# A change to a kernel

A Trainium2 kernel in Tile. Each change is traced through the code before it is run; then its result is given, and at the end why.

## The inputs

From the reference program:

~~~python
D_MODEL = 1024
BATCH = 1
SEQ = 256
DEPTH = 2
D_FF = 2816
NORM_EPS = 1e-5
CONV_W = 3
HEAD_SIZE = 64
N_HEADS = D_MODEL // HEAD_SIZE
D_DECAY_LORA = 64
D_AAA_LORA = 64
D_MV_LORA = 32
D_GATE_LORA = 160
GN_EPS = 64e-5
N_MIX = 6
N_CONV = (DEPTH + 1) // 2
N_RWKV = DEPTH // 2
N_VRES = max(N_RWKV - 1, 0)
kernel_name = "hybrid_shortconv_rwkv7_macaron"
_drawn_inputs = setup_inputs
def setup_inputs(seed: int = 0) -> dict:
    key = jax.random.key(seed)
    ks = iter(jax.random.split(key, 40))
    nrm = lambda shape, scale: jax.random.normal(next(ks), shape, jnp.float32) * scale
    uni = lambda shape, lo, hi: jax.random.uniform(next(ks), shape, jnp.float32, lo, hi)
    D, F, H, N = D_MODEL, D_FF, N_HEADS, HEAD_SIZE
    R = N_RWKV
    return {
        "x": nrm((BATCH, SEQ, D), 1.0),
        "norm_g": 1.0 + nrm((DEPTH, 3, D), 0.02),
        "final_g": 1.0 + nrm((D,), 0.02),
        "ffn_w_gu": nrm((DEPTH, 2, D, 2 * F), D ** -0.5),
        "ffn_w_d": nrm((DEPTH, 2, F, D), F ** -0.5),
        "conv_w_in": nrm((N_CONV, D, 3 * D), D ** -0.5),
        "conv_w": nrm((N_CONV, CONV_W, D), CONV_W ** -0.5),
        "conv_w_out": nrm((N_CONV, D, D), D ** -0.5),
        "rwkv_mu": uni((R, N_MIX, D), 0.0, 1.0),
        "rwkv_w_rkv": nrm((R, 3, D, D), D ** -0.5),
        "rwkv_w0": uni((R, D), -5.0, 1.0),
        "rwkv_w1": nrm((R, D, D_DECAY_LORA), D ** -0.5),
        "rwkv_w2": nrm((R, D_DECAY_LORA, D), 0.1 * D_DECAY_LORA ** -0.5),
        "rwkv_a0": nrm((R, D), 0.1),
        "rwkv_a1": nrm((R, D, D_AAA_LORA), D ** -0.5),
        "rwkv_a2": nrm((R, D_AAA_LORA, D), 0.1 * D_AAA_LORA ** -0.5),
        "rwkv_g1": nrm((R, D, D_GATE_LORA), D ** -0.5),
        "rwkv_g2": nrm((R, D_GATE_LORA, D), D_GATE_LORA ** -0.5),
        "rwkv_k_k": 0.85 + nrm((R, D), 0.02),
        "rwkv_k_a": 1.0 + nrm((R, D), 0.02),
        "rwkv_r_k": nrm((R, H, N), 0.1),
        "rwkv_ln_w": 1.0 + nrm((R, D), 0.02),
        "rwkv_ln_b": nrm((R, D), 0.02),
        "rwkv_w_o": nrm((R, D, D), D ** -0.5),
        "rwkv_v0": 1.0 + nrm((N_VRES, D), 0.1),
        "rwkv_v1": nrm((N_VRES, D, D_MV_LORA), D ** -0.5),
        "rwkv_v2": nrm((N_VRES, D_MV_LORA, D), 0.1 * D_MV_LORA ** -0.5),
    }
def setup_inputs(seed=0):
    import zlib
    import numpy as np
    out = dict(_drawn_inputs(seed))
    spreads = {}
    factors = {'final_g': 21.532,
     'rwkv_w1': 8.0,
     'rwkv_w2': 8.0,
     'rwkv_a0': 2.925,
     'rwkv_a1': 4.096,
     'rwkv_a2': 3.281,
     'rwkv_k_k': 200.0,
     'rwkv_k_a': 6.442,
     'rwkv_ln_w': 58.918,
     'rwkv_ln_b': 61.254}
    for name, (base, spread) in spreads.items():
        noise = np.random.default_rng([zlib.crc32(name.encode()), seed]).standard_normal(out[name].shape)
        drawn = base * np.exp(spread * noise) if base else spread * noise
        out[name] = __import__('jax').numpy.asarray(drawn.astype(out[name].dtype))
    for name, factor in factors.items():
        out[name] = (out[name] * factor).astype(out[name].dtype)
    return out
~~~

## The kernel

This version passes the check below. Parts that the changes do not touch are left out, as marked.

~~~python
from collections import deque
from contextlib import ExitStack, contextmanager, nullcontext
from types import SimpleNamespace
import concourse.bass as bass
import concourse.tile as tile
from concourse import mybir
from concourse._compat import with_exitstack
from concourse.masks import make_identity
F32 = mybir.dt.float32
F32R = mybir.dt.float32r
AF = mybir.ActivationFunctionType
ALU = mybir.AluOpType
AX = mybir.AxisListType
T = 256
D = 1024
F = 2816
H = 16
KT = D // 128
FT = F // 128
KAPPA = 0.6065306597126334
class Trunk:
    def __init__(self, ctx, tc, bufs):
        self.tc, self.nc = tc, tc.nc
        nc = tc.nc
        self.const = ctx.enter_context(tc.tile_pool(name="const", bufs=1))
        self.rwp = ctx.enter_context(tc.tile_pool(name="rwp", bufs=1))
        self.front = ctx.enter_context(tc.tile_pool(name="front", bufs=1))
        self.dram = ctx.enter_context(tc.tile_pool(name="dram", bufs=1, space=bass.MemoryType.DRAM))
        self.parts, self.to_part, self.to_split, self.to_store = {}, deque(), deque(), deque()
        self.trp = ctx.enter_context(tc.tile_pool(name="trp", bufs=2, space=bass.MemoryType.PSUM))
        self.turn = False
        self.raw_bufs, self.hi_bufs, self.lo_bufs = bufs
        self.fixed = self.const.tile([128, 1298], F32, name="fixed")
# ... lines 34 to 36 left out
        self.x = self.const.tile([128, 2, D], F32, name="x")
        self.nhalf = self.fixed_cols(8)
        nc.gpsimd.memset(self.nhalf, -0.5)
    def load(self, dst, src):
        return self.tc.keep_in_program_order(self.nc.sync.dma_start(dst, src))
    def mm(self, out, lhsT, rhs):
        self.tc.keep_in_program_order(self.nc.tensor.matmul(out, lhsT, rhs, start=True, stop=True))
    def tp(self, out, in_):
        self.tc.keep_in_program_order(self.nc.tensor.transpose(out=out, in_=in_, identity=self.ident))
    def fixed_cols(self, n):
        c0 = self.fixed_used
        self.fixed_used += n
        return self.fixed[:, c0:c0 + n]
    @contextmanager
    def wide_weights(self):
        with self.tc.tile_pool(name="wp", bufs=1, reuse_waits="tile") as self.wp:
            yield
    @contextmanager
    def banks(self, **bufs):
        with self.tc.tile_pool(name="ps", bufs=1, space=bass.MemoryType.PSUM, reuse_waits="tile") as ps:
            self.ps, self.bank_bufs = ps, bufs
            self.mm_tags = deque(bufs)
            yield
    def bank(self, tag, name=None):
        if tag in ("pair0", "pair1"):
            return self.pair[:, int(tag[-1])]
        return self.ps.tile([128, 512], F32, tag=tag, name=name or tag, bufs=self.bank_bufs[tag])
    def mm_bank(self, name):
        self.mm_tags.rotate(-1)
        return self.bank(self.mm_tags[-1], name)
    def tr_bank(self, name):
        return self.trp.tile([128, 512], F32, tag="tr", name=name, bufs=2)
    def weights(self, src, shape, name, between=()):
        nc = self.nc
        raw = self.wp.tile(shape, F32, tag="raw", name="raw_" + name, bufs=self.raw_bufs)
        hi = self.wp.tile(shape, F32R, tag="whi", name="hi_" + name, bufs=self.hi_bufs)
        lo = self.wp.tile(shape, F32R, tag="wlo", name="lo_" + name, bufs=self.lo_bufs)
        n = shape[1] // (len(between) + 1)
        for i in range(len(between) + 1):
# ... lines 76 to 81 left out
            if i < len(between):
                between[i]()
            nc.scalar.copy(hi[:, ks], raw[:, ks])
            nc.vector.tensor_tensor(lo[:, ks], raw[:, ks], hi[:, ks].bitcast(F32), ALU.subtract)
        return hi, lo
    def product(self, out, xh, xl, wh, wl, start, stop, keep=lambda z: z):
        mm = self.nc.tensor.matmul
        keep(mm(out, xh, wh, start=start, stop=False))
        keep(mm(out, xh, wl, start=False, stop=False))
        keep(mm(out, xl, wh, start=False, stop=stop))
    def split(self, hi, lo, src, keep=lambda z: z):
        keep(self.nc.scalar.copy(hi, src))
        keep(self.nc.vector.tensor_tensor(lo, src, hi.bitcast(F32), ALU.subtract))
    def wide(self, shape, name, tag="xg", bufs=3):
        return self.front.tile(shape, F32, name=name, tag=tag, bufs=bufs)
    def bcast_row(self, row, name):
        g = self.wide([128, D], name, "g", 1)
        for h in range(2):
            hs = slice(h * 512, h * 512 + 512)
            self.load(g[:, hs], row[hs].partition_broadcast(128))
        return g
    def halves(self, t):
        nc, pool = self.nc, self.front
        junk = self.wide([128, D], "junk")
        ss = pool.tile([128, 3], F32, name="ss", tag="ss", bufs=2)
        used = []
        def half(h, c0=0, n=512):
            hs = slice(h * 512 + c0, h * 512 + c0 + n)
            i = len(used)
            used.append(nc.scalar.activation(junk[:, hs], self.x[:, t, hs], AF.Square, accum_out=ss[:, i:i + 1]))
        def rstd():
            ms = pool.tile([128, 2], F32, name="ms", tag="ms", bufs=2)
            if len(used) == 3:
                nc.vector.tensor_tensor(ss[:, 0:1], ss[:, 0:1], ss[:, 1:2], ALU.add)
            n = len(used) - 1
            nc.vector.tensor_scalar(ms[:, 0:1], ss[:, 0:1], 1.0 / D, 1e-5, op0=ALU.mult, op1=ALU.add)
            nc.vector.scalar_tensor_tensor(ms[:, 1:2], ss[:, n:n + 1], 1.0 / D, ms[:, 0:1], ALU.mult, ALU.add)
            rs = pool.tile([128, 1], F32, name="rs", tag="rs", bufs=4)
            self.last_rs = nc.gpsimd.tensor_tensor(rs, ms[:, 1:2], self.nhalf[:, 0:1], ALU.pow)
            return rs
        return half, rstd
    def norm_T(self, g, first=None):
        nc = self.nc
        xh = self.front.tile([128, KT, T], F32R, name="xh")
        xl = self.front.tile([128, KT, T], F32R, name="xl")
        rstd, now = [], {}
        def step(t, h, c0=0, n=512):
# ... lines 129 to 131 left out
            def post():
                pt = self.tr_bank(f"xT{t}{h}")
                for j in range(4):
                    self.tp(pt[:, j * 128:(j + 1) * 128], self.x[:, t, h * 512 + j * 128:h * 512 + (j + 1) * 128])
# ... lines 136 to 168 left out
    def norm_rows(self):
        nc = self.nc
        now, xn = {}, {}
        after = SimpleNamespace(first=None, late=deque())
        after.ready = [self.narrow(("k", 0, i), "k") for i in range(3)]
        def turn(t):
            out = []
            for h in range(2):
                out.append(self.tr_bank("hT"))
                for j in range(4):
                    nc.tensor.transpose(out=out[h][:, j * 128:(j + 1) * 128],
                                        in_=xn[t][:, h * 512 + j * 128:h * 512 + (j + 1) * 128], identity=self.ident)
            return out
# ... lines 182 to 194 left out
        after.turn = turn
# ... lines 196 to 236 left out
    def ffn_weights(self, w_gu, c=0, kh=0, between=()):
        between = between or (lambda: None,) * (c + kh == 1)
        wv = w_gu.rearrange("(k p) f -> p k f", p=128)
        return self.weights(tuple(wv[:, 4 * kh:4 * kh + 4, u * F + c * 256:u * F + c * 256 + 256] for u in range(2)),
                            [128, 4, 2, 256], "gu", between)
    def conv_weights(self, w_in, c=0, kh=0):
        between = (lambda: None,) * (c + kh == 1)
        wv = w_in.rearrange("(k p) f -> p k f", p=128)[:, 4 * kh:4 * kh + 4]
        if c < 4:
            return self.weights(tuple(wv[:, :, u * D + c * 256:u * D + c * 256 + 256] for u in (1, 2)),
                                [128, 4, 2, 256], "ci", between)
        return self.weights(wv[:, :, c * 512 - 4 * 512:c * 512 - 3 * 512], [128, 4, 512], "ci")
    def inner_part(self, normed, ps, ws, t, ks, keep):
        wh, wl = (z.rearrange("p k u f -> p k (u f)") if len(z.shape) == 4 else z for z in ws)
        ts = slice(t * 128, t * 128 + 128)
        for k in ks:
            self.product(ps, normed.xh[:, k, ts], normed.xl[:, k, ts], wh[:, k % 4], wl[:, k % 4],
                         k == 0, k == KT - 1, keep)
    def inner(self, normed, name, weights, c):
        ps = [self.mm_bank(f"{name}{t}") for t in range(2)]
# ... lines 257 to 267 left out
    def ffn(self, normed, w_gu, w_d, follow, beside=True, first=0):
        nc, tc = self.nc, self.tc
        with tc.tile_pool(name="ffn", bufs=1, side="right", reuse_waits="tile") as pool, \
                (nullcontext() if normed.ps else self.banks(mm=6)):
            rstd = normed.rstd
            ah = pool.tile([128, FT, T], F32R, name="ah")
            al = pool.tile([128, FT, T], F32R, name="al")
            if normed.ps:
                normed.ready.extend(self.ffn_weights(w_gu, 1, kh) for kh in range(2))
            for c in range(FT // 2):
                if beside and c >= first:
                    self.part_some(1 + c % 2)
                ps = (normed.ps if normed.ps and c == 0 else
                      self.inner(normed, "gu", lambda c, kh: self.ffn_weights(w_gu, c, kh), c))
                pt = self.tr_bank("aT").rearrange("p (j t) -> p j t", j=2)
                for t in range(2):
                    s = pool.tile([128, 256], F32, name="s", tag="s", bufs=2)
# ... lines 285 to 287 left out
                    a = pool.tile([128, 256], F32, name="a", tag="a", bufs=2)
# ... lines 289 to 296 left out
    def conv(self, normed, w_in, cw, w_out, follow):
        nc, tc = self.nc, self.tc
        with tc.tile_pool(name="conv", bufs=1, reuse_waits="tile") as pool, self.banks(mm=6):
            rstd = normed.rstd
            uh = pool.tile([128, KT, T], F32R, name="uh")
            ul = pool.tile([128, KT, T], F32R, name="ul")
            cT = pool.tile([128, KT, T], F32, name="cT")
            project = lambda c: self.inner(normed, "ci", lambda c, kh: self.conv_weights(w_in, c, kh), c)
            for c in range(4):
                self.part_some(1 + c % 2)
                ps = project(c)
                pt = self.tr_bank("zT").rearrange("p (j t) -> p j t", j=2)
                for t in range(2):
                    s = pool.tile([128, 256], F32, name="s", tag="s", bufs=2)
                    nc.scalar.activation(s, ps[t][:, 0:256], AF.Copy, scale=rstd[t])
                    z = pool.tile([128, 256], F32, name="z", tag="z", bufs=2)
# ... lines 313 to 323 left out
            for c in range(2):
                self.part_some(1)
                ps = project(4 + c)
                b = pool.tile([128, 2, 512], F32, name="b", tag="b", bufs=2)
                for t in range(2):
                    nc.scalar.activation(b[:, t], ps[t], AF.Copy, scale=rstd[t])
                for i in range(2):
                    pt = self.tr_bank("bT").rearrange("p (j t) -> p j t", j=2)
                    for t in range(2):
                        for j in range(2):
# ... lines 334 to 337 left out
                    u = pool.tile([128, 2, T], F32, name="u", tag="u", bufs=2)
                    nc.vector.tensor_tensor(u, pt, cT[:, ks], ALU.mult)
                    self.split(uh[:, ks], ul[:, ks], u)
            step, out = follow()
            self.project_out(uh, ul, KT, w_out, 1.0, [1, 1, 2], step, out)
        return out
    def channel_vectors(self, rows, src_list):
        nc = self.nc
        v = self.wide([rows, 128], "cvec")
        r0 = 0
        for src in src_list:
            s = src.rearrange("m (k p) -> (m k) p", p=128)
            self.load(v[r0:r0 + s.shape[0]], s)
            r0 += s.shape[0]
        pt = self.tr_bank("cvT")
        nc.tensor.transpose(out=pt[:, :rows], in_=v, identity=self.ident[:rows, :rows])
        vT = self.fixed_cols(rows)
        nc.vector.tensor_copy(vT, pt[:, :rows])
        return vT
    def wkv_constants(self):
        nc = self.nc
        sel = nc.gpsimd.affine_select
        def tri(op):
            m = self.fixed_cols(64)
            nc.gpsimd.memset(m, 1.0)
            for e in range(2):
                r = slice(64 * e, 64 * e + 64)
                sel(out=m[r], in_=m[r], pattern=[[1, 64]], base=0, channel_multiplier=-1, compare_op=op, fill=0.0)
            return m
        self.masks = self.fixed[:, self.fixed_used:self.fixed_used + 128]
        self.strict = tri(ALU.is_gt)
        self.incl = tri(ALU.is_ge)
        self.eye = self.fixed_cols(64)
        nc.gpsimd.tensor_tensor(self.eye, self.incl, self.strict, ALU.subtract)
        self.lev = {}
        for l in (1, 2, 4, 8, 16):
            self.lev[l] = m = self.fixed_cols(64)
            nc.gpsimd.memset(m, 0.0)
            for e in range(2):
                r = slice(64 * e, 64 * e + 64)
                me = m[r]
                v = me.rearrange("p (b h r) -> p b h r", h=2, r=l)[:, :, 0]
                nc.gpsimd.memset(v, 1.0)
                nb = 32 // l
                sel(out=v, in_=v, pattern=[[-2 * l, nb], [0, l]], base=-l, channel_multiplier=1,
                    compare_op=ALU.is_ge, fill=0.0)
                sel(out=v, in_=v, pattern=[[2 * l, nb], [0, l]], base=2 * l - 1, channel_multiplier=-1,
                    compare_op=ALU.is_ge, fill=0.0)
                sel(out=me, in_=me, pattern=[[-1, 64]], base=0, channel_multiplier=1,
                    compare_op=ALU.not_equal, fill=1.0)
        self.cum = self.fixed_cols(128)
        nc.gpsimd.memset(self.cum, 0.0)
        for e in range(2):
            r = slice(64 * e, 64 * e + 64)
            nc.gpsimd.tensor_copy(self.cum[r, r], self.incl[r])
        pt = self.tr_bank("count")
        ones = self.fixed_cols(8)
        nc.gpsimd.memset(ones, 1.0)
        nc.tensor.matmul(pt[:, 0:8], self.cum, ones, start=True, stop=True)
        self.decay = self.fixed_cols(8)
        for i, (m, a) in enumerate(((-KAPPA / 2, 0.0), (KAPPA / 2, 0.0), (-KAPPA / 2, KAPPA / 2))):
            nc.vector.tensor_scalar(self.decay[:, i:i + 1], pt[:, i:i + 1], m, a, op0=ALU.mult, op1=ALU.add)
    def wkv_static(self, pool):
        nc = self.nc
        self.xfix, self.p32 = [], []
        for i in range(2):
            xfix = pool.tile([128, 4, 2, 64], F32, name=f"xfix{i}")
            p32 = pool.tile([128, 4, 64], F32, name=f"p32{i}")
            for z in (xfix[:, :, 0], xfix[:, :, 1], p32):
                nc.gpsimd.tensor_copy(z, self.eye.unsqueeze(1).broadcast_to([128, 4, 64]))
            self.xfix.append(xfix)
            self.p32.append(p32)
    @staticmethod
    def tokens(z, c, e):
        return z[64 * c:64 * c + 64].rearrange("p (q e j) -> p q e j", e=2, j=64)[:, :, e]
    def wkv_inverse(self, pool, u, par, duo):
        nc = self.nc
        x1, p32 = self.xfix[par], self.p32[par]
        all4 = lambda m: m.unsqueeze(1).broadcast_to([128, 4, 64])
        by2 = lambda z: z.rearrange("p (c q) m -> p c q m", c=2)
        src = duo.rearrange("p c (q i m) -> p c q i m", q=2, i=2)
        def ready(l):
            old = by2(x1[:, :, 1]) if l == 1 else src[:, :, :, 1]
            xr = pool.tile([128, 4, 2, 64], F32, name=f"xr{par}", bufs=1) if l > 1 else x1
            def rest():
                if l > 1:
                    n = 2 if l < 32 else 1
                    nc.scalar.copy(xr.rearrange("p (c q) i m -> p c q i m", c=2)[:, :, :, 0:n], src[:, :, :, 0:n])
            if l < 32:
                pb = pool.tile([128, 4, 64], F32, name=f"pb{par}", bufs=1)
                nc.vector.transpose(by2(pb), old)
                rest()
                nc.vector.tensor_tensor(pb, pb, all4(self.lev[l]), ALU.mult)
            else:
                pb = p32
                for e in range(2):
                    lo, hi = slice(64 * e, 64 * e + 32), slice(64 * e + 32, 64 * e + 64)
                    nc.vector.transpose(by2(pb)[hi, :, :, 0:32], old[lo, :, :, 32:64])
                rest()
            return pb, xr
        pb, xr = ready(1)
        yield
        for l in (1, 2, 4, 8, 16, 32):
            n = 2 if l < 32 else 1
            for q in range(2):
                for c in range(2):
                    for e in range(2):
                        re, out = slice(64 * e, 64 * e + 64), slice(64 * (e ^ c), 64 * (e ^ c) + 64)
                        i = 2 * c + q
                        self.mm(src[out, c, q, 0:n], pb[re, i], xr[re, i, 0:n])
            yield
            if l < 32:
                pb, xr = ready(2 * l)
            else:
                u["tt"] = pool.tile([128, 2, 2, 64], F32, name="tt", bufs=2)
                nc.scalar.copy(u["tt"], src[:, :, :, 0])
            yield
    def wkv_chunk(self, pool, u, c, first, nxt, y):
        nc = self.nc
        ar, bkt, br, tt, hvu, pc = u["ar"], u["bkt"], u["br"], u["tt"], u["hvu"][c], u["pc"][:, :, c]
        if first:
            for e in range(2):
                nc.gpsimd.memset(hvu[64 * e:64 * e + 64, :, e], 0.0)
        ps = self.bank("ch").rearrange("p (i q m) -> p i q m", i=4, q=2)
        both = [(p, e, slice(64 * e, 64 * e + 64), slice(64 - 64 * e, 128 - 64 * e)) for p in range(2) for e in range(2)]
        halves = both[0:2]
        for p, e, re, ro in both:
            self.mm(ps[re, 0, p], ar[:, c, p, e, 0], hvu[:, p, e])
        for p, e, re, ro in both:
            self.mm(ps[ro, 2, p], ar[:, c, p, e, 1], hvu[:, p, e])
        yield
        rc = pool.tile([128, 2, 64], F32, name="rc", bufs=1)
        nc.scalar.copy(rc, ps[:, 0])
        yield
        for p, e, re, ro in both:
            self.mm(ps[re, 1, p], tt[re, c, p], rc[re, p])
        keeps = nxt is not None and not first
        for _, e, re, ro in halves if keeps else ():
            self.tc.keep_in_program_order(nc.tensor.matmul(ps[re, 3], self.eye[re], hvu[re, :, e], start=True, stop=False))
        yield
        for _, e, re, ro in halves:
            (nc.vector.tensor_copy, nc.scalar.copy)[e](hvu[re, :, e], ps[re, 1])
        for _, e, re, ro in halves:
            nc.scalar.copy(self.tokens(y, c, e), ps[ro, 2])
        yield
        if nxt is not None:
            for p, e, re, ro in both:
                self.tc.keep_in_program_order(nc.tensor.matmul(ps[re, 3, p], bkt[:, c, p, e], hvu[:, p, e],
                                                               start=not keeps, stop=not keeps or p == 1))
        for p, e, re, ro in both:
            self.mm(ps[ro, 0, p], br[re, c, p], hvu[re, p, e])
        yield
        if nxt is not None:
            for _, e, re, ro in halves:
                nc.vector.tensor_tensor(nxt[re, :, e], ps[re, 3], pc[re].unsqueeze(2).broadcast_to([64, 2, 64]), ALU.mult)
        for _, e, re, ro in halves:
            yv = self.tokens(y, c, e)
            nc.vector.tensor_tensor(yv, ps[ro, 0], yv, ALU.add)
        yield
    def part_later(self, key, src):
        self.to_part.append((key, src))
    def part_some(self, n):
        nc = self.nc
        while self.to_store:
            key, hl = self.to_store.popleft()
            self.parts[key] = self.dram.tile([128, 2, 512], F32, name="parts_%d" % len(self.parts))
            self.load(self.parts[key], hl)
        while self.to_split:
            key, hl = self.to_split.popleft()
            hi, lo = hl[:, 0].bitcast(F32R), hl[:, 1]
            nc.scalar.copy(hi, lo)
            nc.vector.tensor_tensor(lo.bitcast(F32R), lo, hi.bitcast(F32), ALU.subtract)
            self.to_store.append((key, hl))
        for _ in range(min(n, len(self.to_part))):
            key, src = self.to_part.popleft()
            hl = self.part_tile("hl_p")
            raw = hl[:, 1]
            self.load(raw.rearrange("p (k n) -> p k n", k=2) if len(src.shape) == 3 else raw, src)
            self.to_split.append((key, hl))
    def part_tile(self, name):
        return self.rwp.tile([128, 2, 512], F32, tag="hl", name=name, bufs=8)
    def narrow(self, key, name):
        hl = self.part_tile("hl_" + name)
        self.load(hl, self.parts[key])
        return hl[:, 0].bitcast(F32R), hl[:, 1].bitcast(F32R)
    def mixed_lora(self, mu, w1, a1):
        nc = self.nc
        out = []
        for k0 in range(0, KT, 4):
            w = self.part_tile("wa1")[:, 0].rearrange("p (k n) -> p k n", k=4)
            for i, src in enumerate((w1, a1)):
                self.load(w[:, :, 64 * i:64 * i + 64],
                          src[k0 * 128:k0 * 128 + 512].rearrange("(k p) n -> p k n", p=128))
            both = self.part_tile("wboth").rearrange("p i (k n) -> p i k n", k=4)
            prev, here = both[:, 0], both[:, 1]
            for i in range(2):
                for k in range(4):
                    cs = slice(64 * i, 64 * i + 64)
                    nc.gpsimd.tensor_scalar(prev[:, k, cs], w[:, k, cs], mu[:, 3 + i, k0 + k:k0 + k + 1], None,
                                            op0=ALU.mult)
            nc.gpsimd.tensor_tensor(here, w, prev, ALU.subtract)
            out.append((here, prev))
        return out
    def rwkv(self, normed, g, mu, wa1, prm, follow, w_gu, ctx):
        nc, tc = self.nc, self.tc
        while self.to_part or self.to_split or self.to_store:
            self.part_some(2)
        with tc.tile_pool(name="rwkv", bufs=1, side="right", reuse_waits="tile") as cp:
            xs = {n: [cp.tile([128, KT, T], F32R, name=f"x{n}{p}") for p in "hl"] for n in "rv"}
            xs["k"] = [self.front.tile([128, KT, T], F32R, name="x" + p) for p in "hl"]
            gT = cp.tile([128, 2, T], F32, name="gT")
            g2 = self.wide([128, D], "g2a", "g", 1), cp.tile([128, 256], F32, name="g2b")
            rows = {}
            def row_tile(q, *names):
                tl = self.wide([128, len(names), 256], "rows")
                for i, n in enumerate(names):
                    self.load(tl[:, i], prm[n][q * 256:q * 256 + 256].partition_broadcast(128))
                    rows[q, n] = tl[:, i]
            def row_loads():
                row_tile(0, "k_k", "k_a", "r_k")
                row_tile(0, "ln_w", "ln_b")
                self.load(g2[0], prm["g2"][0:128])
                for j in range(4):
                    self.load(g2[1][32 * j:32 * j + 32], prm["g2"][128:160, 256 * j:256 * j + 256])
            lora = []
            for n in "wa":
                lT = cp.tile([65, T], F32, name=n + "T")
                o = cp.tile([65, D], F32, name=n + "2")
                lora.append((lT, o))
            krv = {}
            def project(q, n, bank, keep=lambda z: z):
                xh, xl = xs[n]
                at = {}
                def run(k0, ws):
                    if k0 == 0:
                        at["ps"] = self.bank(bank).rearrange("p (t n) -> p t n", t=2)
                    (wh, wl), = ([z.rearrange("p (k n) -> p k n", k=2) for z in w] for w in ws)
                    for t in range(2):
                        if t == 1:
                            yield
                        ts = slice(t * 128, t * 128 + 128)
                        for k in range(k0, k0 + 2):
                            self.product(at["ps"][:, t], xh[:, k, ts], xl[:, k, ts], wh[:, k - k0], wl[:, k - k0],
                                         k == 0 and t == 0, k == KT - 1 and t == 1, keep)
                    if k0 == KT - 2:
                        krv[q, n] = cp.tile([128, 2, 256], F32, name="p" + n, bufs=3 if n == "v" else 2)
                        nc.scalar.copy(krv[q, n], at["ps"])
                    yield
                return [([(n, q, k0 // 2)], lambda ws, k0=k0: run(k0, ws))
                        for k0 in range(0, KT, 2)]
            with tc.tile_pool(name="rwkvA", bufs=1, reuse_waits="tile") as pool, self.banks(mm=6):
                P = [p for q in (1, 2, 3) for n in "krv" for p in project(q, n, "pj", self.tc.keep_in_program_order)]
                loaded = {}
                def ahead():
                    for i in range(4):
                        loaded[i] = [self.narrow(P[i][0][0], "n")]
                self.rwkv_inputs(pool, normed, g, mu, wa1, prm, xs, lora, gT, project, row_loads, ahead)
                with tc.issue_after(self.last_rs.ins):
                    self.wkv_static(cp)
            first = []
            def first_weights():
                for kh in range(2):
                    parts = [cp.tile([128, 4, 2, 256], F32, name=f"w{kh}{p}", tag=f"x{'rv'[kh]}{p}") for p in "hl"]
                    first.append([z.bitcast(F32R) for z in parts])
                    for k in (0, 2):
                        for u in range(2):
                            yield ("gu", 4 * kh + k, u), [z[:, k:k + 2, u] for z in parts]
            ctx.enter_context(self.banks(ch=1, fin=1, pj=2))
            self.pair = self.ps.tile([128, 2, 512], F32, name="pair", bufs=1)
            with tc.tile_pool(name="rwkvB", bufs=1, reuse_waits="tile") as pool:
                out = self.rwkv_heads(pool, prm, krv, lora, gT, g2, rows, row_tile, P, loaded, follow,
                                      first_weights(), first)
        return out
    def rwkv_inputs(self, pool, normed, g, mu, wa1, prm, xs, lora, gT, project, row_loads, ahead):
        nc = self.nc
        hT = pool.tile([128, KT, T + 1], F32, name="hT")
        nc.gpsimd.memset(hT[:, :, 0:1], 0.0)
        for lT, _ in lora:
            nc.gpsimd.memset(lT[64:65], 1.0)
        wa = self.mm_bank("wa")
        keep = self.tc.keep_in_program_order
        h0 = hT[:, :, 1:T + 1]
        xx = pool.tile([128, KT, T], F32, name="xx")
        def here(t, banks):
            for h, pt in enumerate(banks):
                for j in range(4):
                    k, out = 4 * h + j, slice(1 + t * 128, 129 + t * 128)
                    if h + t < 2:
                        nc.scalar.activation(hT[:, k, out], pt[:, j * 128:j * 128 + 128], AF.Copy, scale=g[:, k:k + 1])
                    else:
                        nc.vector.tensor_scalar(hT[:, k, out], pt[:, j * 128:j * 128 + 128], g[:, k:k + 1], None,
                                                op0=ALU.mult)
        def less(t):
            ts = slice(t * 128, t * 128 + 128)
            nc.vector.tensor_tensor(xx[:, :, ts], hT[:, :, ts], h0[:, :, ts], ALU.subtract)
        def adapt(t, ks):
            for k in ks:
                for i, w in enumerate(wa1[k // 4]):
                    t0 = t * 128 + 1 - i
                    keep(nc.tensor.matmul(wa[:, t * 128:t * 128 + 128], w[:, k % 4], hT[:, k, t0:t0 + 128],
                                          start=i + k == 0, stop=i == 1 and k == KT - 1))
        def mix(i, k0, n):
            m = pool.tile([128, n, T], F32, name="xs", bufs=3)
            for k in range(k0, k0 + n):
                nc.vector.scalar_tensor_tensor(m[:, k - k0], xx[:, k], mu[:, i, k:k + 1], h0[:, k],
                                               ALU.mult, ALU.add)
            return m
        wg = pool.tile([128, KT, 256], F32, name="l5")
        pg = [self.mm_bank("l") for _ in range(2)]
        def gate_weights():
            self.load(wg[:, :, 0:160], prm["g1"].rearrange("(k p) n -> p k n", p=128))
            for j in range(1, 4):
                nc.gpsimd.tensor_copy(wg[:, :, 128 + 32 * j:160 + 32 * j], wg[:, :, 128:160])
        def gate():
            for k0 in range(0, KT, 2):
                m = mix(5, k0, 2)
                for j in range(2):
                    for i, z in enumerate(pg):
                        keep(nc.tensor.matmul(z[:, 0:T], wg[:, k0 + j, i * 128:i * 128 + 128], m[:, j], start=k0 + j == 0,
                                              stop=k0 + j == KT - 1))
# ... lines 658 to 661 left out
            self.load(lora[i][1][0:64], prm[n + "2"])
            self.load(lora[i][1][64:65], prm[n + "0"])
        def weights(m):
            if m < len(steps):
                ws.append([self.narrow(z, steps[m][1]) for z in steps[m][2]])
        with self.tc.manual_schedule(engines={mybir.EngineType.Activation, mybir.EngineType.DVE}):
            here(0, normed.banks)
            ws.extend([z] for z in normed.ready)
            for m in range(len(ws), 3):
                weights(m)
            adapt(0, range(7))
            less(0)
            here(1, normed.turn(1))
            adapt(0, range(7, KT))
            less(1)
            adapt(1, range(KT))
            for m in range(len(steps) + 2):
                if m < len(steps):
                    k0, n = steps[m][0:2]
                    hi, lo = (z[:, k0:k0 + 2] for z in xs[n])
                    parts[m] = hi, lo, mix(dict(k=1, r=0, v=2)[n], k0, 2)
                    nc.scalar.copy(parts[m][0], parts[m][2])
                    weights(m + 3)
                if m == 2:
                    nc.scalar.activation(lora[0][0][0:64], wa[0:64, 0:T], AF.Tanh)
                    nc.scalar.copy(lora[1][0][0:64], wa[64:128, 0:T])
                if m == 9:
                    gate_weights()
                if 0 <= m - 2:
                    deque(runs.popleft())
                if 0 <= m - 1 < len(steps):
                    hi, lo, z = parts.pop(m - 1)
                    nc.vector.tensor_tensor(lo, z, hi.bitcast(F32), ALU.subtract)
                    runs.append(steps[m - 1][3](ws.popleft()))
                    next(runs[-1])
            gate()
            ahead()
            for i, z in enumerate(pg):
                nc.scalar.activation(gT[:, i], z[:, 0:T], AF.Tanh, scale=0.5)
                nc.vector.tensor_scalar(gT[:, i], gT[:, i], 0.5, 0.5, op0=ALU.mult, op1=ALU.add)
    def rwkv_heads(self, pool, prm, krv, lora, gT, g2, rows, row_tile, P, loaded, follow,
                   first_weights, first):
        nc = self.nc
        tt, stt = nc.vector.tensor_tensor, nc.vector.scalar_tensor_tensor
        hd = lambda z: z.rearrange("p (h j) -> p h j", j=64)
        bc = lambda z: z.unsqueeze(2).broadcast_to([128, 4, 64])
        T2 = lambda name, b=1: pool.tile([128, 256], F32, name=name, bufs=b)
        s4 = lambda name, b=2: pool.tile([128, 4], F32, name=name, bufs=b)
        us, o = [], {}
        keep = self.tc.keep_in_program_order
        def front(n):
            q, t = divmod(n, 2)
            ts, cs = slice(t * 128, t * 128 + 128), slice(q * 256, q * 256 + 256)
            u = dict(bon=s4("bon", 4), hvu=[])
            us.append(u)
            k, r = (krv[q, i][:, t] for i in "kr")
            P, PP, kk, am, rt = (T2(i) for i in ("P", "PP", "kk", "am", "rt"))
            iP, b = (T2(i, 2) for i in ("iP", "b"))
            sa = pool.tile([128, 2, 256], F32, name="sa")
            z = self.tr_bank("z").rearrange("p (i n) -> p i n", i=2)
            for i, (lT, w2) in enumerate(lora):
                self.mm(z[:, i], lT[:, ts], w2[:, cs])
            yield
            nc.gpsimd.tensor_tensor(kk, k, rows[q, "k_k"], ALU.mult)
            nc.scalar.activation(sa, z, AF.Tanh, scale=0.5)
            yield
            s, a = sa[:, 0], sa[:, 1]
            nc.scalar.activation(b, kk, AF.Square)
            stt(am, a, 1.0, rows[q, "k_a"], ALU.subtract, ALU.mult)
            stt(am, am, 2.0, k, ALU.add, ALU.mult)
            yield
            cp = self.tr_bank("cum")
            self.mm(cp[:, 0:256], self.cum, s)
            yield
            ss, rn = s4("ss4"), s4("rn4")
            nc.vector.tensor_reduce(ss, hd(b), AX.X, ALU.add)
            nc.vector.tensor_scalar(ss, ss, 1e-24, None, op0=ALU.max)
            nc.gpsimd.tensor_tensor(rn, ss, self.nhalf[:, 0:4], ALU.pow)
            yield
            tt(PP, cp[:, 0:256], s, ALU.subtract)
            nc.scalar.activation(P, cp[:, 0:256], AF.Exp, scale=-KAPPA / 2, bias=self.decay[:, 0:1])
            nc.scalar.activation(PP, PP, AF.Exp, scale=-KAPPA / 2, bias=self.decay[:, 2:3])
            yield
            nc.gpsimd.tensor_tensor(rt, r, P, ALU.mult)
            tt(hd(kk), hd(kk), bc(rn), ALU.mult)
            yield
            stt(b, a, 1.0, kk, ALU.add, ALU.mult)
            stt(PP, kk, -1.0, PP, ALU.mult, ALU.mult)
            yield
            nc.scalar.activation(iP, cp[:, 0:256], AF.Exp, scale=KAPPA / 2, bias=self.decay[:, 1:2])
            stt(b, b, 0.5, iP, ALU.mult, ALU.mult)
            stt(iP, am, 0.5, iP, ALU.mult, ALU.mult)
            nc.gpsimd.tensor_tensor(am, r, am, ALU.mult)
            nc.gpsimd.tensor_tensor(am, am, rows[q, "r_k"], ALU.mult)
            yield
            x0 = self.xfix[n % 2][:, :, 1]
            ar = u["ar"] = pool.tile([128, 2, 2, 2, 2, 64], F32, name="ar", bufs=3)
            bkt = u["bkt"] = pool.tile([128, 2, 2, 2, 64], F32, name="bkt", bufs=3)
            br = u["br"] = pool.tile([128, 2, 2, 64], F32, name="br", bufs=3)
            bk = pool.tile([128, 2, 2, 2, 64], F32, name="bk")
            for pair, own in (((PP, rt), True), ((b, iP), False)):
                pt = self.tr_bank("wT").rearrange("p (i q t) -> p i q t", i=2, q=2)
                for j, src in enumerate(pair):
                    for p in range(2):
                        self.tp(pt[:, j, p], src[:, p * 128:p * 128 + 128])
                yield
                pv = pt.rearrange("p i q (c s) -> p i c q s", c=2)
                for j in range(2):
                    if own:
                        for e in range(2):
                            re = slice(64 * e, 64 * e + 64)
                            nc.scalar.copy(ar[re, :, :, e, j], pv[re, j])
                    else:
                        nc.scalar.copy(bk[:, :, :, j], pv[:, j])
                yield
            f = lambda z: z.rearrange("p c q t -> p (c q) t")
            by4 = lambda m, n=64: m.unsqueeze(1).broadcast_to([m.shape[0], 4, n])
            gb, gk = (z.rearrange("p (c q s t) -> p c q s t", c=2, q=2, s=2)
                      for z in (self.tr_bank("G0"), self.tr_bank("G1")))
            own = [(e, slice(64 * e, 64 * e + 64), slice(64 - 64 * e, 128 - 64 * e)) for e in range(2)]
            for c in range(2):
                for p in range(2):
                    for e, re, ro in own:
                        self.mm(gb[re, c, p], bk[re, c, p, 0], ar[re, c, p, e])
                    for e, re, ro in own:
                        self.mm(gk[ro, c, p], bk[re, c, p, 1], ar[re, c, p, e])
            yield
            nc.vector.copy_predicated(x0, by4(self.strict).bitcast(mybir.dt.uint32), f(gb[:, :, :, 0]))
            u["inv"] = inverse(n)
            next(u["inv"])
            yield
            nc.vector.tensor_tensor(f(br), f(gb[:, :, :, 1]), by4(self.incl), ALU.mult)
            yield
            for e, re, ro in own:
                nc.vector.tensor_tensor(ar[ro, :, :, e].rearrange("p c q s t -> p (c q) (s t)"),
                                        gk[ro].rearrange("p c q s t -> p (c q) (s t)"), by4(self.masks[ro], 128), ALU.mult)
                for c in range(2):
                    self.load(bkt[re, c, :, e], self.tokens(b, c, e))
                    self.load(bkt[ro, c, :, e], self.tokens(iP, c, e))
                yield
            cp = self.tr_bank("PT")[:, 0:256]
            for p in range(2):
                self.tp(cp[:, p * 128:p * 128 + 128], P[:, p * 128:p * 128 + 128])
            u["pc"] = s4("pc", 3).rearrange("p (q c) -> p q c", q=2)
            nc.scalar.copy(u["pc"], cp.rearrange("p (q c s) -> p q c s", q=2, c=2)[:, :, :, 63])
            nc.vector.tensor_reduce(u["bon"], hd(am), AX.X, ALU.add)
            nc.vector.tensor_scalar(u["bon"], u["bon"], 0.5, None, op0=ALU.mult)
            yield
        def inverse(n):
            q, t = divmod(n, 2)
            for i, _ in enumerate(self.wkv_inverse(pool, us[n], n % 2, self.pair[:, :, 0:256])):
                if i in (6, 8):
                    c = i // 2 - 3
                    h = pool.tile([128, 2, 2, 64], F32, name="hvu", bufs=6)
                    for e in range(2):
                        self.load(h[64 - 64 * e:128 - 64 * e, :, e], self.tokens(krv[q, "v"][:, t], c, e))
                    us[n]["hvu"].append(h)
                yield
        def chain(n):
            u = us[n]
            u["y"] = T2("y", 2)
            for c in range(2):
                nxt = u["hvu"][1] if c == 0 else us[n + 1]["hvu"][0] if n % 2 == 0 else None
                yield from self.wkv_chunk(pool, u, c, n % 2 == 0 and c == 0, nxt, u["y"])
        def finish(n):
            q, t = divmod(n, 2)
            ts, cs = slice(t * 128, t * 128 + 128), slice(q * 256, q * 256 + 256)
            u, v, y = us[n], krv[q, "v"][:, t], us[n]["y"]
            s1, s2, rn = s4("s1"), s4("s2"), s4("rn4b")
            bv = T2("bv")
            nc.vector.tensor_reduce(s1, hd(y), AX.X, ALU.add)
            stt(hd(y), bc(s1), -1.0 / 64, hd(y), ALU.mult, ALU.add)
            yield
            nc.scalar.activation(bv, y, AF.Square)
            yield
            nc.vector.tensor_reduce(s2, hd(bv), AX.X, ALU.add)
            nc.vector.tensor_scalar(s2, s2, 1.0 / 64, 64e-5, op0=ALU.mult, op1=ALU.add)
            nc.gpsimd.tensor_tensor(rn, s2, self.nhalf[:, 0:4], ALU.pow)
            nc.gpsimd.tensor_tensor(hd(bv), hd(v), bc(u["bon"]), ALU.mult)
            nc.gpsimd.tensor_tensor(bv, bv, rows[q, "ln_b"], ALU.add)
            yield
            gp = self.bank("fin", "g")[:, 0:256]
            qs = slice(32 * q, 32 * q + 32)
            keep(nc.tensor.matmul(gp, gT[:, 0, ts], g2[0][:, cs], start=True, stop=False))
            keep(nc.tensor.matmul(gp, gT[qs, 1, ts], g2[1][qs], start=False, stop=True))
            yield
            tt(hd(y), hd(y), bc(rn), ALU.mult)
            tt(y, y, rows[q, "ln_w"], ALU.mult)
            yield
            tt(y, y, bv, ALU.add)
            tt(y, y, gp, ALU.mult)
            yield
            if t == 0:
                o[q] = [pool.tile([128, 2, T], F32R, name="o" + p, bufs=3) for p in "hl"]
            pt = self.bank("fin", "oT").rearrange("p (k t) -> p k t", k=4)[:, 0:2]
            for j in range(2):
                self.tp(pt[:, j], y[:, j * 128:(j + 1) * 128])
            yield
            self.split(o[q][0][:, :, ts], o[q][1][:, :, ts], pt)
            yield
        def out_steps(q, order, banks=("pj",), step=None):
            ws = {}
            def run(t, h, new):
                if new:
                    ws[h] = new
                ts, hs = slice(t * 128, t * 128 + 128), slice(h * 512, h * 512 + 512)
                ps = self.bank(banks[h % len(banks)])
                oh, ol = o[q]
                for j, (wh, wl) in enumerate(ws[h]):
                    if j == 1:
                        yield
                    self.product(ps, oh[:, j, ts], ol[:, j, ts], wh, wl, j == 0, j == 1, keep)
                tt(self.x[:, t, hs], self.x[:, t, hs], ps, ALU.add)
                if step:
                    posts.append(step(t, h))
                yield
            src = lambda h: [("o", 2 * q + j, h) for j in range(2)]
            return [(src(h) if t == 0 else [], lambda new, t=t, h=h: run(t, h, new)) for t, h in order]
        by_h, by_t = [(0, 0), (1, 0), (0, 1), (1, 1)], [(0, 0), (0, 1), (1, 0), (1, 1)]
        O = [out_steps(q, by_h) for q in range(3)]
        counts = [21, 10, 7, 10, 8, 10, 4, 12, 6, 8]
        step, after = follow()
        posts = deque()
        tail = out_steps(3, by_t, step=step)
        todo = deque(P + O[0] + O[1] + O[2] + tail)
        sources = deque((i, z, None) for i, (src, _) in enumerate(todo) for z in src if i >= len(loaded))
        done = [0, len(loaded)]
        def feed():
            if done[0] >= len(P):
                for j, z in enumerate(first_weights):
                    sources.insert(2 * j, (None, *z))
            while sources and (done[1] < 8 or sources[0][2]):
                i, key, to = sources.popleft()
                if to:
                    for j in range(2):
                        self.load(to[j], self.parts[key][:, j].rearrange("p (k n) -> p k n", k=2))
                else:
                    loaded.setdefault(i, []).append(self.narrow(key, "n"))
                    done[1] += 1
        def filler():
            if now:
                src, run = now.pop()
                next(run)
                done[0] += 1
                done[1] -= (2, 1, 0)[len(src)]
            else:
                src, run = todo.popleft()
                run = run(loaded.pop(done[0], []))
                next(run)
                now.append((src, run))
        now = []
        score = (
            'FFF',
            '**F*FFFL***FFLFF*FF***FL**F*FLFF****LFF*FF*L*',
            'FIFIF*F*IFL**IFF*FL*IILF*FIILFF*kFIIF**FLFIIFFLF*',
            'I*FCFIFL*CFICLF*I*CFFICFFIL*CFICICFILCFI*CFFF*FLIILCCF*',
            'FFFI*FFCLC*NFI*FCNCILIN*F*FICFFICFNICLNCFINLkCIFINCFF*F**NFLIICCFFF*L',
            'FI*CLFIFFCNFI*CNCIN**LF*FICFFIFCNICLNCILNFCIFINFCFF**NFLIICCFFF*Lw',
            '*IFCFI*CNFLNFFICCIN*L**FFICFFICICLFNCNLINFkCIFFINC*FF*F*NLICICFFFL',
            '*IFFIC*LCFIFNCNC*INF*L*FFICFFICFILFNCNCNLCIIFIFCNFFF*ICCLNLwI',
            'FFF*I*FCFIFC*LNFICNIF*CN**FLFFICICNFIFCFLNINCI*LCFFICFLF**NI*ICN*CL',
            'FICI*CNNIC*LLICN*I*CICNILCCNINL*CIINCN*L*IICCLw',
            'CNCL*NCC*NL*CC*LNNCNC*LCC*NNL*CC*L',
        )
        fronts = (step for n in range(8) for step in front(n))
        feed()
        for _ in score[0]:
            next(fronts)
        with self.tc.manual_schedule(engines={mybir.EngineType.Activation, mybir.EngineType.DVE}):
            for n, order in zip(range(-2, 8), score[1:]):
                steps = dict(F=fronts, C=chain(n) if n >= 0 else None, N=finish(n - 1) if n >= 1 else None,
                             I=us[n + 1]["inv"] if -1 <= n < 7 else None)
                for i in order:
                    if i == "*":
                        filler()
                    elif i == "L":
                        feed()
                    elif i == "k":
                        row_tile((n + 3) // 2, "k_k", "k_a", "r_k")
                    elif i == "w":
                        row_tile(n // 2, "ln_w", "ln_b")
                    else:
                        next(steps[i])
        after.ps = [self.bank(tag, f"gu{t}") for t, tag in enumerate(("pair0", "pair1"))]
        def inner(t, k):
            self.inner_part(after, after.ps[t], first[k // 2], t, range(2 * k, 2 * k + 2), keep)
# ... lines 948 to 950 left out
        for i in end:
# ... lines 952 to 962 left out
            else:
                inner(*divmod(int(i), 4))
        self.mm_tags = deque(("ch", "fin", "pj", "pj", "pair0", "pair1"))
        return after
@with_exitstack
# ... lines 968 to 970 left out
    def before(emit, then):
        emit()
        return then()
    fw = lambda i, j: lambda: k.ffn_weights(ffn_w_gu[i, j])
    def load_x(t, h):
        hs = slice(h * 512, h * 512 + 512)
        k.load(k.x[:, t, hs], x[0, t * 128:t * 128 + 128, hs])
# ... lines 978 to 1013 left out
_INS = ['x', 'norm_g', 'final_g', 'ffn_w_gu', 'ffn_w_d', 'conv_w_in', 'conv_w', 'conv_w_out', 'rwkv_mu', 'rwkv_w_rkv',
        'rwkv_w0', 'rwkv_w1', 'rwkv_w2', 'rwkv_a0', 'rwkv_a1', 'rwkv_a2', 'rwkv_g1', 'rwkv_g2', 'rwkv_k_k', 'rwkv_k_a',
        'rwkv_r_k', 'rwkv_ln_w', 'rwkv_ln_b', 'rwkv_w_o']
def kernel(**inputs):
# ... lines 1018 to 1022 left out
    for name in _INS:
        a = np.ascontiguousarray(inputs[name])
        arrays[f"in_{name}_dram"] = a
        args.append(nc.dram_tensor(f"in_{name}_dram", a.shape, mybir.dt.from_np(a.dtype), kind="ExternalInput").ap())
    args.append(nc.dram_tensor("out_0_dram", (1, T, D), F32, kind="ExternalOutput").ap())
# ... lines 1028 to 1032 left out
~~~

## The check

Each version is built for the chip and then run in the instruction-level simulator with its race detector on. The run must end, and the outputs must be finite and agree with the reference within bounds. A version can fail by a data race, a semaphore race, a deadlock, NaN or inf, wrong values, a read of memory that it has not written, or a refusal by the build. The simulator fills memory that was never written with NaN and refuses most reads of bytes that still belong to an earlier tile. Tile gives a tile its slot at its first write; tiles of one tag take their slots in the order in which the code first writes them, while other ready work may be reordered; a deadlock over slots is found when the kernel is built.

## Change 1, to the kernel above

~~~diff
--- before.py
+++ after.py
@@ -476,7 +476,7 @@
             self.tc.keep_in_program_order(nc.tensor.matmul(ps[re, 3], self.eye[re], hvu[re, :, e], start=True, stop=False))
         yield
         for _, e, re, ro in halves:
-            (nc.vector.tensor_copy, nc.scalar.copy)[e](hvu[re, :, e], ps[re, 1])
+            nc.scalar.copy(hvu[re, :, e], ps[re, 1])
         for _, e, re, ro in halves:
             nc.scalar.copy(self.tokens(y, c, e), ps[ro, 2])
         yield
@@ -799,7 +799,7 @@
                     self.load(bkt[re, c, :, e], self.tokens(b, c, e))
                     self.load(bkt[ro, c, :, e], self.tokens(iP, c, e))
                 yield
-            cp = self.tr_bank("PT")[:, 0:256]
+            cp = self.bank("fin", "PT")[:, 0:256]
             for p in range(2):
                 self.tp(cp[:, p * 128:p * 128 + 128], P[:, p * 128:p * 128 + 128])
             u["pc"] = s4("pc", 3).rearrange("p (q c) -> p q c", q=2)
~~~

### Trace

1. The hunks.
- Hunk 1, `wkv_chunk`: the e=0 copy `hvu[re, :, e] <- ps[re, 1]` moves from VectorE to ScalarE. It touches bank "ch" and tag "hvu".
- Hunk 2, `front`: the PSUM tile "PT" moves from pool `trp` (tag "tr", bufs=2) to pool `ps` (tag "fin", bufs=1). Shape [128, 512] F32 and slice `[:, 0:256]` are unchanged.

2. Hunk 1, operands. For e=0, `re` = 0:64. The input is PSUM [64, 2, 64] fp32, columns 128:256 of "ch"; the output is SBUF `hvu[0:64, :, 0]`, fp32. ScalarE reads PSUM and writes SBUF, and both operands start at partition 0. `self.mm(ps[re, 1, p], tt[re, c, p], rc[re, p])` writes those columns for p=0,1 one stage earlier.

3. Hunk 1, ordering. ScalarE now runs the hvu copies for e=0 and e=1, then the two `nc.scalar.copy(self.tokens(y, c, e), ps[ro, 2])`. The destinations are disjoint. Can TensorE touch "ch" or `hvu[0:64]` during the new copy? Earlier readers are `mm(ps[re, 0, p], ar..., hvu[:, p, e])`, `mm(ps[ro, 2, p], ar..., hvu[:, p, e])` and the `self.eye[re]` matmul. Later ones are the `bkt` and `br` matmuls. All go through tile access patterns, from which Tile makes the waits, and two engines on one bank of a tile are serialised. The copy waits only on matmuls written before it, so no cycle arises. No instruction is removed, only a VectorE wait on TensorE is handed to ScalarE.

4. Hunk 2, is "fin" defined? `ctx.enter_context(self.banks(ch=1, fin=1, pj=2))` precedes `rwkv_heads`, and `front` runs only there, so `bank_bufs["fin"]` = 1. The size is the same 2 KiB. Banks: ch 1 + fin 1 + pj 2 + pair 2 + tr 2 = 8, as before.

5. Life of "PT". Two transposes write columns 0:128 and 128:256. `nc.scalar.copy(u["pc"], ...[:, :, :, 63])` reads columns 63, 127, 191, 255, all written. Write and read lie in one step, the last of `front`. Yields per front: 8 before the pair loop, 4 in it, 1 after the G matmuls, 2, 2, then the PT step: 18. The total is 8 × 18 = 144, and PT(k) is F number 18(k+1).

6. Lives of the other "fin" tiles, by N step of `finish`. "g" is written at N4 and last read at N6 (`tt(y, y, gp, ALU.mult)`). "oT" is written at N7 and last read at N8 (`self.split`). The suspicion: does a PT step fall between N4 and N6, or between N7 and N8? If so, PT waits on a reader written later.

7. F counts per score string: 3, 21, 18, 17, 20, 16, 17, 15, 17, 0, 0. Running totals: 3, 24, 42, 59, 79, 95, 112, 127, 144, which agrees with step 5. PT positions: PT0 is F15 of string 1, PT1 F12 of string 2, PT2 F12 of string 3, PT3 F13 of string 4, PT4 F11 of string 5, PT5 F13 of string 6, PT6 F14 of string 7, PT7 F17 of string 8. Strings 1 to 3 hold no N.

8. Placement against N.
- String 4: `...FICFNICLNCFINLkCIFINCFF*F**N...`. F10 precedes N4, then N5, F11, N6, F12, N7, and F13 is the first F of `CFF*`. PT3 lies between N7 and N8 of finish(0).
- String 5: `...IFCNICLNCILNFCIFINFCFF**N`. F8, N4, N5, N6, F9, F10, N7, F11. Again between N7 and N8.
- String 6: `...LFNCNLINFkCIFFINC*FF*F*N`. F9, N4, N5, N6, F10 to F12, N7, F13. The same gap.
- String 7: F14 is the last F of `CNFFF*`, after N6 and before N7. The bank is free.
- String 8: F17 follows N6 and precedes N7. Free as well.

9. Following PT3. "oT" holds the only "fin" slot from N7. Its release depends on `self.split` at N8: `scalar.copy(hi, src)` and the VectorE subtract. The PT transposes need that slot. The copy into `u["pc"]` needs the PT transposes and is a ScalarE instruction written before N8's ScalarE copy. The loop runs under `manual_schedule(engines={Activation, DVE})`, read as holding those two engines to the written order, which the score exists to set; the Trainium skill does not describe that call, but it states in "PSUM — Partial Sum Buffer" that the ScalarE queue is strict FIFO. The cycle: pc copy waits on the PT transposes, these wait on the release of "oT", the release waits on the split's ScalarE copy, and that copy stands behind the pc copy.

10. TensorE adds to it: `self.tp` keeps program order, so later kept matmuls queue behind the blocked PT transposes.

11. Weighing. Hunk 1 closes on Tile's dependencies. Hunk 2 needs no space and reads only written bytes, but with `fin=1` it closes a cycle over the slot at PT3, repeated at PT4 and PT5, on every schedule that keeps ScalarE's written order. The build should find this slot deadlock before any simulation.

Verdict before the run: it deadlocks (chance of passing: 6 in 100).

### Result

The version deadlocked.

~~~text
DeadlockException: Deadlock detected!
Tile kk_7819 (needed by I-7828, InstTensorTensor from kernel.py::725) is waiting for a slot of tag 'kk' (without tag= or offset=, a tile's tag is its name) of pool 'rwkvB' (bufs=1); all of that tag's slots are held by kk_7506.
Tile hl_n_7485 (needed by I-7486, InstDMACopy from kernel.py::41) is waiting for a slot of tag 'hl' of pool 'rwp' (bufs=8); all of that tag's slots are held by hl_n_6865, hl_n_6966, hl_n_6968, hl_n_7142, hl_n_7191, hl_n_7250, hl_n_7371, hl_n_7483.
Tile PT_7466 (needed by I-7467, InstMatmult from kernel.py::45) is waiting for a slot of tag 'fin' of pool 'ps' (bufs=1); all of that tag's slots are held by oT_7437.
If the tiles on a line above must be live at the same time, raise bufs= for their tag or give some of them another tag.
  line 1028, in kernel: with tile.TileContext(nc, schedule_with_timeline_sim=True) as tc:
~~~

## Trying a fix

`PT_7466` waits for the one "fin" slot, held by `oT_7437`; the kk and hl waits follow. Step 9 has the cycle, but not the place. `front` has 19 steps: 8+1 before the pair loop, 4, 3, 2, 1. The score strings hold 3, 19, 19, 17, 21, 19, 19, 16, 18, 1 F. So PT3 and PT4 follow N8. PT5 is F16 of string 6 and PT6 F16 of string 7, both between N7, which writes "oT", and N8, whose `split` releases it. ScalarE's kept order puts PT's copy before that split. Hunk 2 set this off. One repair is to release "oT" before either PT. Moving N8 one F earlier in the two strings does so within 8 banks and keeps both hunks.

~~~diff
--- before.py
+++ after.py
@@ -918,6 +918,6 @@
             'FFFI*FFCLC*NFI*FCNCILIN*F*FICFFICFNICLNCFINLkCIFINCFF*F**NFLIICCFFF*L',
             'FI*CLFIFFCNFI*CNCIN**LF*FICFFIFCNICLNCILNFCIFINFCFF**NFLIICCFFF*Lw',
-            '*IFCFI*CNFLNFFICCIN*L**FFICFFICICLFNCNLINFkCIFFINC*FF*F*NLICICFFFL',
-            '*IFFIC*LCFIFNCNC*INF*L*FFICFFICFILFNCNCNLCIIFIFCNFFF*ICCLNLwI',
+            '*IFCFI*CNFLNFFICCIN*L**FFICFFICICLFNCNLINFkCIFFINC*FF*NF*LICICFFFL',
+            '*IFFIC*LCFIFNCNC*INF*L*FFICFFICFILFNCNCNLCIIFIFCNFFNF*ICCLLwI',
             'FFF*I*FCFIFC*LNFICNIF*CN**FLFFICICNFIFCFLNINCI*LCFFICFLF**NI*ICN*CL',
             'FICI*CNNIC*LLICN*I*CICNILCCNINL*CIINCN*L*IICCLw',
~~~

Each string keeps its letters and counts, so every generator takes the same number of steps. N8 needs only the transposes of N7, and both now stand before PT5 and PT6. PT0 to PT2 precede all N steps; PT3, PT4 and PT7 fall after an N8 and before the next N4. The second feed of `LL` finds little to do. The space total is unchanged. The remaining risk is a miscount in a long string or a slot wait elsewhere, which seems small. Chance of passing: 88 in 100.

The patched version passed the check.

The run confirms that placing N8 before PT5 and PT6 ends the deadlock, and the `hvu` copy passes with it; the patched version was not run on a chip. The patch cures the fault and keeps both hunks. It gives up the old order: PT5 and PT6 now wait for the split. Writing the two F steps after N8 instead would also take PT5 and PT6 out of the gap; that was not run. "ScalarE's kept order" rests on `manual_schedule`, whose code is not printed.

## Why change 1 failed

A tile waits while all slots of its tag are held, as the message states; so the last readers of the holders must not all stand, on an engine held to written order, behind work that needs the waiting tile. Before the change PT used tag "tr", which has two slots and whose earlier tiles had their readers written first. While the score runs, tag "fin" served `finish` alone, which reads each of its tiles before it writes the next.

On a chip. The build stops while the instructions are being ordered, so no program exists and nothing reaches a chip.

The trace in hindsight. Right mechanism, wrong trips. Steps 6 and 9 decided it; step 9 guessed the effect of `manual_schedule`.

- Step 5, "8 before the pair loop", "144": 9, so 19 yields, 152 in total, and PT(k) is F number 19(k+1).
- Step 7, "3, 21, 18, 17, 20, 16, 17, 15, 17, 0, 0": 3, 19, 19, 17, 21, 19, 19, 16, 18, 1, 0; every PT position shifts.
- Step 8, "PT3 lies between N7 and N8": PT3 (18th of string 4) and PT4 (16th of string 5) follow N8. "The bank is free" in string 7: PT6 is its 16th, inside the gap. PT7 opens string 9. The F numbers set against N in strings 4 to 7 are miscounted too; string 6 names the right gap, but PT5 is its 16th F, not its 13th.
- Steps 9 and 11, "at PT3, repeated at PT4 and PT5": PT5, then PT6.

The patched version keeps the ScalarE `hvu` copy and PT's tag "fin".

To carry over. When a tile moves onto a tag whose slots can all be held, in hand-interleaved generators, count the yields and score positions exactly. Check whether its first write lands while other tiles hold every slot and, if so, whether the last read that would free one stands, on an engine held to written order, behind work that needs the new tile.
